# A change to a kernel

A Trainium2 kernel in raw Bass. Each change is traced through the code before it is run; then its result is given, and at the end why.

## The inputs

From the reference program:

~~~python
D_MODEL = 1024
BATCH = 1
SEQ = 1024
DEPTH = 2
CHUNK = 64
N_EVEN = (DEPTH + 1) // 2
N_ODD = DEPTH // 2
RMS_EPS = 1e-6
L2_EPS = 1e-6
F32 = jnp.float32
BRANCH_WIDTH = D_MODEL // 2
MIX_WIDTH = 2 * BRANCH_WIDTH
GDN_HEAD_DIM = 128
GDN_HEADS = BRANCH_WIDTH // GDN_HEAD_DIM
GDN_CONV = 4
SWA_HEAD_DIM = 64
SWA_Q_HEADS = BRANCH_WIDTH // SWA_HEAD_DIM
SWA_KV_HEADS = SWA_Q_HEADS // 4
SWA_KV_WIDTH = SWA_KV_HEADS * SWA_HEAD_DIM
SWA_WINDOW = 128
SWA_WINDOW_CHUNKS = SWA_WINDOW // CHUNK
REL_BUCKETS = 32
REL_MAX_DIST = SWA_WINDOW
S5_GROUP = 16
S5_GROUPS = BRANCH_WIDTH // S5_GROUP
S5_STATE = 64
RWKV_HEAD_DIM = 64
RWKV_HEADS = BRANCH_WIDTH // RWKV_HEAD_DIM
RWKV_DECAY_LORA = 64
RWKV_A_LORA = 64
RWKV_GN_EPS = 64e-5
RWKV_SHIFT_WIDTH = 3 * BRANCH_WIDTH + RWKV_DECAY_LORA + RWKV_A_LORA
EVEN_SIZES = (3 * BRANCH_WIDTH, GDN_HEADS, GDN_HEADS, BRANCH_WIDTH, BRANCH_WIDTH, SWA_KV_WIDTH, SWA_KV_WIDTH, BRANCH_WIDTH)
EVEN_COLS = sum(EVEN_SIZES)
~~~

The reference program's inputs, by name, type and shape:

~~~text
x: float32 [1, 1024, 1024]
even_norm: float32 [1, 1024]
even_w_in: float32 [1, 1024, 3336]
gdn_conv_w: float32 [1, 4, 1536]
gdn_a_log: float32 [1, 4]
gdn_dt_bias: float32 [1, 4]
gdn_out_norm: float32 [1, 128]
swa_q_norm: float32 [1, 64]
swa_k_norm: float32 [1, 64]
swa_sinks: float32 [1, 8]
even_w_out: float32 [1, 1024, 1024]
rel_bias: float32 [32, 8]
odd_norm: float32 [1, 1024]
odd_w_in: float32 [1, 1024, 3200]
s5_lambda_re: float32 [1, 32, 64]
s5_lambda_im: float32 [1, 32, 64]
s5_log_step: float32 [1, 32]
s5_b_re: float32 [1, 32, 64, 16]
s5_b_im: float32 [1, 32, 64, 16]
s5_c_re: float32 [1, 32, 16, 64]
s5_c_im: float32 [1, 32, 16, 64]
s5_d: float32 [1, 512]
s5_w_glu: float32 [1, 512, 1024]
rwkv_mu: float32 [1, 1664]
rwkv_w0: float32 [1, 512]
rwkv_w2: float32 [1, 64, 512]
rwkv_a0: float32 [1, 512]
rwkv_a2: float32 [1, 64, 512]
rwkv_k_k: float32 [1, 512]
rwkv_k_a: float32 [1, 512]
rwkv_r_k: float32 [1, 8, 64]
rwkv_ln_w: float32 [1, 512]
rwkv_ln_b: float32 [1, 512]
odd_w_out: float32 [1, 1024, 1024]
~~~

## The kernel

This version passes the check below. Parts that the changes do not touch are left out, as marked.

~~~python
from contextlib import ExitStack
import math
import numpy as np
import concourse.bass as bass
from concourse import mybir
F32 = mybir.dt.float32
F32R = mybir.dt.float32r
I32 = mybir.dt.int32
ALU = mybir.AluOpType
ACT = mybir.ActivationFunctionType
AX = mybir.AxisListType.X
D, T, P = 1024, 1024, 128
KT = D // P
NT = T // P
W = D // 2
WB = W // P
# ... lines 17 to 23 left out
NEG = -1.0e30
# ... lines 25 to 34 left out
def constants():
    c = np.zeros((P, C_ALL), np.float32)
    j, i = np.arange(P)[:, None], np.arange(P)[None, :]
    c[:, C_ID:C_ID + P] = j == i
    c[:, C_ONE:C_ONE + P] = 1
    c[:, C_ONE2:C_ONE2 + P] = j // 64 == i // 64
    for m in range(2):
        c[:, C_M4 + 256 * m:C_M4 + 256 * m + P] = j <= i
# ... lines 43 to 49 stand in the diff
    bucket = (rel > 0) * half + np.where(n < exact, n, np.minimum(large, half - 1))
    c[bucket, C_HOT + np.arange(191)] = 1
    c[:, C_START:C_START + T] = np.arange(T) % P != 0
    c[:, C_SUM + 31] = 1
    c[:64, C_SUM2 + 31] = 1
    c[64:, C_SUM2 + 32] = 1
    c[:, C_PARAM], c[:, C_PARAM + 1] = 1, 1
    for at, n, scale, eps in ((0, 8, 1, 64 * RMS_EPS), (8, 2, 1 / 64, RMS_EPS), (10, 4, 128, 128 * L2_EPS), (14, 4, 1, L2_EPS)):
# ... lines 58 to 61 left out
class Core:
    def __init__(self, nc, ctx):
        self.nc, self.ctx = nc, ctx
        self.n_sem = 0
        self.taken = []
# ... lines 67 to 71 left out
        self.ps = ctx.enter_context(nc.psum_tensor("banks", [P, 8, 512], F32))
    def sem(self, name):
        handle = self.nc.alloc_semaphore(name=name)
        self.n_sem += 1
        self.taken.append(handle)
        return handle
    def end_part(self):
        with self.nc.Block() as block:
            @block.gpsimd
            def _(pool):
                for handle in self.taken:
                    pool.sem_clear(handle)
        for handle in self.taken:
            self.nc.release_semaphore(handle)
        self.taken = []
    def rounded(self, name, col, shape):
        t = self.nc.alloc_sbuf_tensor_at(name, [P, int(np.prod(shape))], F32R, offset=self.base + 4 * col)
# ... lines 89 to 92 left out
    def at(self, col, shape, rows=(0, P)):
        n = int(np.prod(shape))
        (lo, area), = [(lo, area) for lo, hi, area in self.areas if lo <= col and col + n <= hi]
        v = area[rows[0]:rows[1], col - lo:col - lo + n]
        if len(shape) == 1:
            return v
        names = "abcd"[:len(shape)]
        return v.rearrange(f"p ({' '.join(names)}) -> p {' '.join(names)}", **{x: s for x, s in zip(names[1:], shape[1:])})
A_CST = 0
A_MISC = 3200
A_BIG = 4224
A_F = [20608 + 4096 * i for i in range(7)]
A_T = 49280
AREAS = (("constants", A_CST, A_BIG), ("big", A_BIG, A_F[0]), ("features", A_F[0], A_T), ("temporaries", A_T, 53168))
class Chain:
    def __init__(self, eng, sem):
        self.eng, self.sem, self.n = eng, sem, 0
    def __call__(self, ins):
        self.n += 1
        ins.then_inc(self.sem, 1)
        self.eng.wait_ge(self.sem, self.n)
def bc(ap, n):
    p, a = ap.shape
    return ap.rearrange("p (a o) -> p a o", o=1).to_broadcast([p, a, n])
# ... lines 117 to 120 left out
def norm_transpose(co, tag, src, gain):
# ... lines 122 to 124 left out
    junk = co.at(A_T, (D,))
    tmp = [co.at(A_T + 1024 + 512 * i, (4, P)) for i in range(2)]
    gn = co.at(A_MISC, (KT,))
    ss, sd, rs = (co.at(A_MISC + 8 + 8 * i, (NT,)) for i in range(3))
    ident = co.at(A_CST + C_ID, (P,))
    loaded = [co.sem(f"{tag}_loaded{i}") for i in range(4)]
    gained, summed, squared, rooted, inverted, scaled, turned, gained_x, high, low = (
        co.sem(f"{tag}_{x}") for x in ("gain", "summed", "squared", "rooted", "inverted", "scaled", "turned", "gained_x", "high", "low"))
    part = lambda x, n: x[:, 4 * (n % 2):4 * (n % 2) + 4, (n // 2) * P:(n // 2 + 1) * P]
    with nc.Block() as block:
        @block.sync
        def _(sp):
            for i in range(NT):
                if i >= 4:
                    sp.wait_ge(turned, 2 * (i - 3))
                sp.dma_start(ring[i % 4], src[i * P:(i + 1) * P, :]).then_inc(loaded[i % 4], 16)
                if i == 0:
                    sp.dma_start(gn, gain.rearrange("(k p) -> p k", p=P)).then_inc(gained, 16)
        @block.scalar
        def _(act):
# ... lines 145 to 155 stand in the diff
                    high_part(2 * i - 2)
                    high_part(2 * i - 1)
            high_part(2 * NT - 2)
            high_part(2 * NT - 1)
        @block.vector
        def _(dve):
            def gained_part(n):
                dve.wait_ge(turned, n + 1)
                if n >= 2:
                    dve.wait_ge(low, n - 1)
                nc.vector.tensor_tensor(tmp[n % 2], co.ps[:, n % 8, :].rearrange("p (k t) -> p k t", t=P),
                                        bc(gn[:, 4 * (n % 2):4 * (n % 2) + 4], P), ALU.mult).then_inc(gained_x, 1)
            dve.wait_ge(gained, 16)
# ... lines 169 to 180 stand in the diff
        @block.gpsimd
        def _(pool):
            for n in range(2 * NT):
                pool.wait_ge(high, n + 1)
                nc.gpsimd.tensor_tensor(part(xl, n), tmp[n % 2], part(xh, n).bitcast(F32), ALU.subtract).then_inc(low, 1)
        @block.tensor
        def _(pe):
            for i in range(NT):
                pe.wait_ge(scaled, i + 1)
                for h in range(2):
# ... lines 191 to 196 left out
                    last.then_inc(turned, 1)
def project(co, tag, w, blocks, conv_w=None, small=None, mu=None):
# ... lines 199 to 204 left out
    raw = [co.at(A_T + RAW * i, (RAW,)) for i in range(2)]
    tmp = [co.at(A_F[5] + 7168, (T,)), co.at(A_T + 2 * RAW, (T,))]
    cw = co.at(A_MISC + 64, (12, 4))
    mus = co.at(A_MISC + 64, (13,))
    wsmall = co.at(A_MISC + 128, (KT * 8,))
    sh, sl = co.small_parts
    loaded = [co.sem(f"{tag}_w{i}") for i in range(NW)]
    spilled = [co.sem(f"{tag}_spilled{i}") for i in range(2)]
    cw_in, small_in, cw_half, high, low, small_high, small_low, multiplied, evacuated, convolved, tanhed, finished, small_done, small_out, pads, dch = (
        co.sem(f"{tag}_{x}") for x in ("cw_in", "small_in", "cw_half", "high", "low", "small_high", "small_low", "multiplied", "evacuated", "convolved",
                                       "tanhed", "finished", "small_done", "small_out", "pads", "dch"))
    NB = len(blocks)
    slot_no, conv_no, post_no, gate_no = {}, {}, {}, {}
    for n, (_, kind, _) in enumerate(blocks):
        for kinds, no in ((("conv", "shift", "gate"), slot_no), (("conv", "shift"), conv_no), (("conv", "gate"), post_no), (("gate",), gate_no)):
            if kind in kinds:
# ... lines 221 to 223 left out
    with nc.Block() as block:
        @block.sync
        def _(sp):
            if small is not None:
                sp.dma_start(wsmall.rearrange("p (k n) -> p k n", k=KT), w[:, small[0]:small[0] + small[1]].rearrange("(k p) n -> p k n", p=P)).then_inc(small_in, 16)
            for n, (col, _, _) in enumerate(blocks):
# ... lines 230 to 238 left out
        def _(pe):
            for n in range(NB):
# ... lines 241 to 243 left out
                for h in range(2):
                    hs = slice(h * 512, (h + 1) * 512)
# ... lines 246 to 249 left out
            if small is not None:
                pe.wait_ge(small_low, 1)
                for t in range(NT):
                    ts_ = slice(t * P, (t + 1) * P)
# ... lines 254 to 268 left out
        def _(act):
# ... lines 270 to 282 left out
            for n, (_, kind, dst) in enumerate(blocks):
# ... lines 284 to 290 left out
                nc.scalar.activation(out.rearrange("p (h t) -> p h t", h=2), co.ps[:, 2 * (n % 2):2 * (n % 2) + 2, :], ACT.Copy,
                                     scale=0.5 if kind == "gate" else 1.0).then_inc(evacuated, 1)
# ... lines 293 to 296 left out
                if n in post_no:
# ... lines 298 to 302 left out
                    nc.scalar.activation(tmp[post_no[n] % 2], out if kind == "gate" else dst, ACT.Tanh).then_inc(tanhed, 1)
# ... lines 304 to 341 left out
def norm_blocks(co, tag, items, params, fetch=()):
    nc = co.nc
    R = 32
    sq = [co.at(A_T + 1024 * i, (T,)) for i in range(3)]
    rows = co.at(A_T + 2048, (T,), (0, R))
# ... lines 347 to 349 left out
    hot = co.hot_r[0:R, :]
    pairs = co.pairs_r[0:R, :, :]
    N = len(items)
    paired, squared, summed, rooted, inverted, high_r, low_r, spread, normed, gated, fetched = (co.sem(f"{tag}_{x}") for x in (
# ... lines 354 to 356 left out
    with nc.Block() as block:
        if fetch:
            @block.sync
            def _(sp):
                for dst, src in fetch:
                    sp.dma_start(dst, src).then_inc(fetched, 16)
                sp.wait_ge(fetched, 16 * len(fetch))
        @block.scalar
        def _(act):
# ... lines 366 to 370 left out
            for h in range(2):
                nc.scalar.activation(rows[:, hs[h]], co.ps[0:R, h, :], ACT.Sqrt, bias=eps, scale=scale).then_inc(rooted, 1)
            for h in range(2):
                act.wait_ge(inverted, h + 1)
                nc.scalar.activation(high[:, hs[h]], rows[:, hs[h]], ACT.Copy).then_inc(high_r, 1)
        @block.gpsimd
        def _(pool):
# ... lines 378 to 380 left out
            for h in range(2):
                pool.wait_ge(high_r, h + 1)
                nc.gpsimd.tensor_tensor(low[:, hs[h]], rows[:, hs[h]], high[:, hs[h]].bitcast(F32), ALU.subtract).then_inc(low_r, 1)
# ... lines 384 to 404 left out
        def _(dve):
            nc.vector.tensor_copy(co.pairs_r[0:R, :, :].rearrange("p i (m c) -> p (i m) c", c=64), bc(co.at(A_CST + C_ID, (10,), (0, R)), 64)).then_inc(paired, 1)
            for h in range(2):
                dve.wait_ge(rooted, h + 1)
                nc.vector.reciprocal(rows[:, hs[h]], rows[:, hs[h]]).then_inc(inverted, 1)
# ... lines 410 to 415 left out
def invert(co, tag, store, xv_at, nl_at, yy_at):
# ... lines 417 to 422 left out
    L = len(LEVELS)
    steps = L - 1
    masked, first, began, ymade, ycopied, zmade, updated = (
        co.sem(f"{tag}_{x}") for x in ("masked", "first", "began", "ymade", "ycopied", "zmade", "updated"))
# ... lines 427 to 516 left out
def gdn_gates(co, a_log, dt_bias):
# ... lines 518 to 526 left out
    loaded, on_act, on_dve, on_pe, dch = (co.sem(f"gate_{x}") for x in ("loaded", "on_act", "on_dve", "on_pe", "dch"))
    with nc.Block() as block:
        @block.sync
        def _(sp):
            sp.dma_start(dtb, dt_bias.rearrange("(o h) -> o h", o=1).to_broadcast([P, HG])).then_inc(loaded, 16)
            sp.dma_start(alog, a_log.rearrange("(o h) -> o h", o=1).to_broadcast([P, HG])).then_inc(loaded, 16)
        @block.scalar
        def _(act):
            act.wait_ge(loaded, 32)
            nc.scalar.activation(v3(beta), ba[:, :, 0:HG], ACT.Tanh, scale=0.5).then_inc(on_act, 1)
            nc.scalar.activation(alog, alog, ACT.Exp).then_inc(on_act, 1)
            act.wait_ge(on_dve, 1)
            nc.scalar.activation(t2, t1, ACT.Abs).then_inc(on_act, 1)
            act.wait_ge(on_act, 3)
            nc.scalar.activation(t2, t2, ACT.Exp, scale=-1.0).then_inc(on_act, 1)
            act.wait_ge(on_dve, 2)
            nc.scalar.activation(t2, t2, ACT.Ln).then_inc(on_act, 1)
            act.wait_ge(on_dve, 4)
            nc.scalar.activation(egc, gc, ACT.Exp).then_inc(on_act, 1)
            nc.scalar.activation(egl, egl, ACT.Exp).then_inc(on_act, 1)
            nc.scalar.activation(ktl, t1, ACT.Exp).then_inc(on_act, 1)
        @block.vector
        def _(dve):
            link = Chain(dve, dch)
            dve.wait_ge(loaded, 32)
            nc.vector.tensor_tensor(v3(t1), ba[:, :, HG:2 * HG], per_head(dtb), ALU.add).then_inc(on_dve, 1)
            dve.wait_ge(on_act, 4)
            link(nc.vector.tensor_scalar(beta, beta, 0.5, 0.5, ALU.mult, ALU.add))
            nc.vector.tensor_scalar(t2, t2, 1.0, None, ALU.add).then_inc(on_dve, 1)
            dve.wait_ge(on_act, 5)
            dve.wait_ge(on_dve, 2)
            link(nc.vector.scalar_tensor_tensor(g, t1, 0.0, t2, ALU.max, ALU.add))
            nc.vector.scalar_tensor_tensor(v3(g), v3(g), -1.0, per_head(alog), ALU.mult, ALU.mult).then_inc(on_dve, 1)
            dve.wait_ge(on_pe, 2)
            link(nc.vector.tensor_copy(gc, co.ps[:, 0, 0:N]))
            link(nc.vector.tensor_copy(egl, co.ps[:, 1, 0:N]))
            nc.vector.tensor_tensor(t1, egl, gc, ALU.subtract).then_inc(on_dve, 1)
            dve.wait_ge(on_act, 6)
            link(nc.vector.scalar_tensor_tensor(nbe, beta, -1.0, egc, ALU.mult, ALU.mult))
        @block.tensor
        def _(pe):
            pe.wait_ge(on_dve, 3)
            nc.tensor.matmul(co.ps[:, 0, 0:N], co.at(A_CST + C_UT0, (P,)), g, start=True, stop=True).then_inc(on_pe, 1)
            nc.tensor.matmul(co.ps[:, 1, 0:N], co.at(A_CST + C_ONE, (P,)), g, start=True, stop=True).then_inc(on_pe, 1)
def gdn_chunks(co):
# ... lines 572 to 581 left out
    products, clipped, decayed, grown, masked, qkd, n_made, q_scaled, turned, k_out, v_out, dch = (
        co.sem(f"gdn_{x}") for x in ("products", "clipped", "decayed", "grown", "masked", "qkd", "n_made", "q_scaled", "turned", "k_out", "v_out", "dch"))
    with nc.Block() as block:
        @block.tensor
        def _(pe):
            for c in range(NT):
# ... lines 588 to 606 left out
                last.then_inc(turned, 1)
        @block.vector
        def _(dve):
            link = Chain(dve, dch)
            for c in range(NT):
# ... lines 612 to 619 left out
                dve.wait_ge(turned, c + 1)
# ... lines 621 to 640 left out
        def _(pool):
            for c in range(NT):
                ct = slice(c * P, (c + 1) * P)
# ... lines 644 to 651 left out
def dt2(co):
    return co.at(A_T + 2560, (HG, P))
def store_slot(co, i):
    return co.at(A_BIG, (NT * HG, 4, P))[:, :, i, :]
def gdn_state(co):
# ... lines 657 to 659 left out
    egl, nbe = co.at(A_MISC + 256 + 32 * 5, (NT * HG,)), co.at(A_MISC + 256 + 32 * 6, (NT * HG,))
    S, R, VN = (co.at(A_T + 512 * i, (HG, P)) for i in range(3))
    bank = lambda b, pair: co.ps[:, 2 * b + pair, 0:256].rearrange("p (h t) -> p h t", h=2)
    zeroed, ks, resid, vn_made, vn_out, outs, o_out, updated = (
        co.sem(f"gds_{x}") for x in ("zeroed", "ks", "resid", "vn_made", "vn_out", "outs", "o_out", "updated"))
    with nc.Block() as block:
# ... lines 666 to 669 left out
        def _(pe):
            pe.wait_ge(zeroed, 1)
            for c in range(NT):
                ct = slice(c * P, (c + 1) * P)
# ... lines 674 to 732 left out
def swa_prepare(co, rel_bias, sinks):
    nc = co.nc
    qh, kd, vw, bias, bias0 = swa_views(co)
    qb, kb, vbp = co.at(A_F[3], (WB, T)), co.at(A_F[4] + 1088, (T,)), co.at(A_F[4], (T + 64,))
# ... lines 737 to 743 stand in the diff
            for h in range(2):
                eng.dma_start(qh[:, :, 2 * b + h, :], qb[64 * h:64 * h + 64, b, :].rearrange("p (n t) -> p n t", t=64)).then_inc(moved, 16)
    with nc.Block() as block:
        @block.sync
        def _(sp):
# ... lines 749 to 755 stand in the diff
            nc.gpsimd.memset(kd[:, :, 0:64], 0.0).then_inc(padded, 1)
            nc.gpsimd.memset(vbp[:, 0:64], 0.0).then_inc(padded, 1)
# ... lines 758 to 767 stand in the diff
                last = nc.tensor.transpose(co.ps[:, 2 + n // 4, (n % 4) * P:(n % 4 + 1) * P], vbp[:, 64 * n:64 * n + P], co.at(A_CST + C_ID, (P,)))
            last.then_inc(turned, 1)
        @block.scalar
        def _(act):
            move(act, (2, 3))
            for h in range(2):
                act.dma_start(sink[64 * h:64 * h + 64, :], sinks.rearrange("(o b h) -> h o b", o=1, h=2)[h].to_broadcast([64, WB])).then_inc(moved, 16)
            act.wait_ge(turned, 1)
            nc.scalar.activation(vw.rearrange("p (b n) d -> p b (n d)", b=4), co.ps[:, 2:6, :], ACT.Copy).then_inc(vout, 1)
# ... lines 777 to 791 stand in the diff
    vw = co.at(A_BIG + 8192 + 2176, (16, P))
    bias = co.at(A_BIG + 8192 + 2176 + 2048, (WB, P))
    bias0 = co.at(A_BIG + 8192 + 2176 + 2048 + 512, (WB, P))
    return qh, kd, vw, bias, bias0
def swa_attend(co, zb):
    nc = co.nc
    qh, kd, vw, bias, bias0 = swa_views(co)
    sink = co.at(A_MISC + 564, (WB,))
    ident = co.at(A_CST + C_ID, (P,))
    C = 2
    sc = [co.at(A_T + 1024 * i, (C * WB, P)) for i in range(3)]
    pt = [co.at(A_BIG + 13440 + 1024 * i, (C * WB, P)) for i in range(2)]
    mx, es, sm = ([co.at(A_MISC + 600 + 32 * i + 8 * j, (C * WB,)) for i in range(3)] for j in range(3))
    steps = T // 64 // C
    scored, shifted, powered, normed, turned, pt_out, mixed, gated, dch = (
        co.sem(f"swa_{x}") for x in ("scored", "shifted", "powered", "normed", "turned", "pt_out", "mixed", "gated", "dch"))
    banks = lambda b: co.ps[:, b:b + C, :].rearrange("p c (h t) -> p (c h) t", h=WB)
    of_chunks = lambda v: v.rearrange("p (c h) -> p c h", c=C)
    sink_c = sink.rearrange("p (o h) -> p o h", o=1).to_broadcast([P, C, WB])
    with nc.Block() as block:
        @block.tensor
        def _(pe):
            def scores(n):
                if n >= 2:
                    pe.wait_ge(shifted, n - 1)
                for c in range(C):
                    for b in range(WB):
                        m = C * n + c
                        last = nc.tensor.matmul(banks(C * (n % 2))[:, WB * c + b, :], qh[:, m, 2 * b:2 * b + 2, :].rearrange("p h t -> p (h t)"),
                                                kd[:, b // 2, 64 * m:64 * m + P], start=True, stop=True)
                last.then_inc(scored, 1)
# ... lines 823 to 836 stand in the diff
                for c in range(C):
                    for b in range(WB):
                        for h in range(2):
                            at = 64 * (WB * c + b)
                            last = nc.tensor.matmul(co.ps[64 * h:64 * h + 64, 6 + n % 2, at:at + 64],
# ... lines 842 to 845 left out
        def _(dve):
            link = Chain(dve, dch)
# ... lines 848 to 851 left out
            def first(n):
                i = n % 3
                dve.wait_ge(scored, n + 1)
                if n >= 3:
                    dve.wait_ge(turned, n - 2)
                if n == 0:
                    link(nc.vector.tensor_tensor(sc[i][:, 0:WB, :], banks(0)[:, 0:WB, :], bias0, ALU.add))
                    link(nc.vector.tensor_tensor(sc[i][:, WB:2 * WB, :], banks(0)[:, WB:2 * WB, :], bias, ALU.add))
                else:
                    link(nc.vector.tensor_tensor(sc[i].rearrange("p (c h) t -> p c (h t)", c=C), co.ps[:, C * (n % 2):C * (n % 2) + C, :],
                                                 bias.rearrange("p (o h) t -> p o (h t)", o=1).to_broadcast([P, C, WB * P]), ALU.add))
# ... lines 863 to 867 left out
            for n in range(steps):
                i = n % 3
                if n + 1 < steps:
# ... lines 871 to 878 left out
            gate(steps - 1)
        @block.scalar
        def _(act):
# ... lines 882 to 886 left out
            for n in range(steps):
                if n + 1 < steps:
                    power(n + 1)
                act.wait_ge(turned, n + 1)
# ... lines 891 to 893 left out
def project_out(co, tag, w, mixed, hi_at, lo_at, res, dst, stored):
# ... lines 895 to 898 left out
    rr = [co.at(A_T + 1024 * i, (D,)) for i in range(3)]
    loaded = [co.sem(f"{tag}_w{i}") for i in range(3)]
    resin = [co.sem(f"{tag}_r{i}") for i in range(3)]
    high_w, high_m, low_w, low_m, multiplied, added = (co.sem(f"{tag}_{x}") for x in ("high_w", "high_m", "low_w", "low_m", "multiplied", "added"))
# ... lines 903 to 955 left out
def start(co, cst):
    nc = co.nc
    loaded, set_ = co.sem("constants"), co.sem("epsilons")
    co.xt = [co.rounded(f"xt_{n}", A_BIG + 8192 * i, (KT, T)) for i, n in enumerate(("hi", "lo"))]
    co.w_parts = [[co.rounded(f"w_{n}{i}", A_F[5] + 3072 + 2048 * m + 1024 * i, (KT, P)) for i in range(2)] for m, n in enumerate(("hi", "lo"))]
    co.small_parts = [co.rounded(f"wsmall_{n}", A_MISC + 704 + 64 * i, (KT, 8)) for i, n in enumerate(("hi", "lo"))]
    co.row_parts = [co.rounded(f"rows_{n}", A_T + 1024 * i, (T,)) for i, n in enumerate(("hi", "lo"))]
    co.hot_r = co.rounded("one_hot", A_MISC + 832, (32,))
    co.pairs_r = co.rounded("pairs", A_T + 3072, (5, P))
    rounded_ident = co.sem("rounded_ident")
    co.eps_at = {RMS_EPS: A_MISC + 568, GN_EPS: A_MISC + 569, 128 * L2_EPS: A_MISC + 570, 64 * RMS_EPS: A_MISC + 571}
# ... lines 967 to 979 left out
def load_columns(co, tag, pairs):
    nc = co.nc
    loaded = co.sem(f"{tag}_loaded")
    with nc.Block() as block:
        @block.sync
        def _(sp):
            for dst, src in pairs:
                sp.dma_start(dst, src).then_inc(loaded, 16)
            sp.wait_ge(loaded, 16 * len(pairs))
def even_layer(co, a, x, dst):
# ... lines 990 to 997 left out
    zg = nc.dram_tensor("even_gates", (2 * WB, P, T), F32, kind="Internal").ap()
# ... lines 999 to 1002 left out
    project(co, "ep", a["even_w_in"][0], blocks, conv_w=a["gdn_conv_w"][0],
            small=(EVEN["beta"], 2 * HG, co.at(A_MISC + 192, (NT, 2 * HG))))
    qn, kn, on = (co.at(A_MISC + 560 + i, (1,)) for i in range(3))
# ... lines 1006 to 1018 left out
    project_out(co, "eout", a["even_w_out"][0], v + zb,
                [A_F[0] + 1024 * k for k in range(KT)], [A_F[2] + 1024 * k for k in range(KT)], x, dst, [co.sem(f"eout_stored{i}") for i in range(3)])
# ... lines 1021 to 1024 left out
TP2 = float(np.float32(np.floor((TWO_PI - TP1) * 2 ** 21) / 2 ** 21))
# ... lines 1026 to 1035 left out
class S5:
    def __init__(self, co):
# ... lines 1038 to 1043 left out
        self.ck = [co.at(A_F[4] + 1024, (NPAIR, 9, SCH)), co.at(A_T, (NPAIR, 9, SCH))]
        self.bp = [co.at(A_F[4] + 1024, (NPAIR, 8, SCH)), co.at(A_T, (NPAIR, 8, SCH))]
        t = A_T + 2304
# ... lines 1047 to 1050 left out
        self.braw = [co.at(B + 12288 + 256 * i, (NPAIR, SCH)) for i in range(2)]
        self.cnat = [co.at(B + 12288 + 512 + 512 * i, (4, 2, SP)) for i in range(2)]
        self.small = lambda i: co.at(A_MISC + 192 + 16 * i, (NPAIR,))
        self.kst = co.at(A_F[0], (SG, P), (0, SCH))
def s5_store_u(co, u, u5):
    nc = co.nc
    u2 = co.at(A_BIG + 4096, (WB, SC8, P))
    turned, stored = co.sem("s5u_turned"), co.sem("s5u_stored")
    with nc.Block() as block:
        @block.vector
        def _(dve):
            for b in range(WB):
                nc.vector.tensor_copy(u2[:, b, :, :], u[:, b, :].rearrange("p (c j) -> p j c", j=SC8)).then_inc(turned, 1)
        @block.sync
        def _(sp):
            for b in range(WB):
                sp.wait_ge(turned, b + 1)
                sp.dma_start(u5[b * P:(b + 1) * P, :, :], u2[:, b, :, :]).then_inc(stored, 16)
            sp.wait_ge(stored, 16 * WB)
def s5_tables(co, a, u5, fetch):
# ... lines 1071 to 1077 stand in the diff
        @block.sync
        def _(sp):
            sp.dma_start(lre, a["s5_lambda_re"][0].rearrange("(a g) p -> g p a", g=2)).then_inc(loaded, 16)
# ... lines 1081 to 1090 stand in the diff
            for j in range(SC8):
                sp.dma_start(s.us[16 * j:16 * j + 16, :, :], u5[:, j, :].rearrange("(g c) n -> c g n", c=SCH)).then_inc(uin, 16)
# ... lines 1093 to 1099 stand in the diff
            nc.scalar.activation(mag8, ar, ACT.Exp, scale=8.0).then_inc(on_act, 1)
            act.wait_ge(on_dve, 2)
            nc.scalar.activation(sn, r_, ACT.Sin).then_inc(on_act, 1)
            nc.scalar.activation(cs, t1, ACT.Sin).then_inc(on_act, 1)
            for i in range(2):
                for n in range(4):
                    act.wait_ge(on_pe, 2 + 4 * i + n)
# ... lines 1107 to 1113 stand in the diff
            last.then_inc(on_pe, 1)
            pe.wait_ge(on_dve, 4)
            for i in range(2):
                for n in range(4):
                    if i:
                        pe.wait_ge(taken, n + 1)
                    for m in range(4):
                        last = nc.tensor.transpose(co.ps[:, 4 + n, m * P:(m + 1) * P], s.bp[i][:, 4 * n + m, :, :].rearrange("p j c -> p (j c)"), ident)
                    last.then_inc(on_pe, 1)
        @block.vector
        def _(dve):
            link = Chain(dve, dch)
            tt, ts, stt = nc.vector.tensor_tensor, nc.vector.tensor_scalar, nc.vector.scalar_tensor_tensor
            dve.wait_ge(on_act, 1)
            link(tt(ai, lim, dt, ALU.mult))
            tt(ar, lre, dt, ALU.mult).then_inc(on_dve, 1)
# ... lines 1130 to 1137 left out
            ts(t1, t1, -1.0, math.pi / 2, ALU.mult, ALU.add).then_inc(on_dve, 1)
            dve.wait_ge(on_pe, 1)
# ... lines 1140 to 1143 left out
            dve.wait_ge(on_act, 5)
# ... lines 1145 to 1152 left out
            link(tt(t2, lbim, lim, ALU.mult))
            link(tt(fre, t1, t2, ALU.add))
            link(tt(fre, fre, den, ALU.mult))
            link(tt(t1, lbim, lre, ALU.mult))
            link(tt(t2, n0, lim, ALU.mult))
# ... lines 1158 to 1163 stand in the diff
                link(nc.vector.tensor_copy(s.pw[i][:, :, 1], (lbre, lbim)[i]))
            for m in (1, 2, 4):
                tm = [co.at(A_BIG + 4096 + 64 * i, (NPAIR, m)) for i in range(2)]
                complex_product(nc, link, [x[:, :, m + 1:2 * m + 1] for x in s.pw], [x[:, :, 1:m + 1] for x in s.pw],
                                [x[:, :, m:m + 1].to_broadcast([P, NPAIR, m]) for x in s.pw], tm)
# ... lines 1169 to 1171 left out
            nc.vector.memset(t1, 0.0).then_inc(on_dve, 1)
            wide = lambda x, n: x.rearrange("p a (o c) -> p a o c", o=1).to_broadcast([P, NPAIR, n, SCH])
            deep = lambda x, n: x.rearrange("p a (k o) -> p a k o", o=1).to_broadcast([P, NPAIR, n, SCH])
            tb = [co.at(A_BIG + 4096 + 2048 * i, (NPAIR, 8, SCH)) for i in range(2)]
            complex_product(nc, link, s.bp, [deep(x, 8) for x in s.pwr], [wide(x, 8) for x in s.bb], tb)
            nc.vector.memset(t1, 0.0).then_inc(on_dve, 1)
            dve.wait_ge(on_pe, 9)
            dve.wait_ge(on_dve, 4)
            tc_ = [co.at(A_BIG + 2304 * i, (NPAIR, 9, SCH)) for i in range(2)]
            complex_product(nc, link, s.ck, [deep(x, 9) for x in s.pw], [wide(x, 9) for x in s.cc], tc_)
            ts(s.ck[1], s.ck[1], -1.0, None, ALU.mult).then_inc(on_dve, 1)
            dve.wait_ge(on_dve, 5)
            nc.vector.memset(t1, 0.0).then_inc(on_dve, 1)
# ... lines 1185 to 1190 left out
def s5_toeplitz(co):
    nc = co.nc
    s = S5(co)
    made, taken, zeroed, placed, dch = (co.sem(f"s5k_{x}") for x in ("made", "taken", "zeroed", "placed", "dch"))
    u0, u1, n0, n1, t1, t2 = (s.small(i) for i in (19, 20, 21, 22, 17, 18))
    with nc.Block() as block:
        @block.vector
        def _(dve):
            link = Chain(dve, dch)
            for i, v in enumerate((1.0, 0.0)):
# ... lines 1201 to 1211 left out
        def _(pe):
            for n in range(4):
                for m in range(4):
                    for g in range(2):
                        a, rows = 4 * n + m, slice(64 * g, 64 * g + 64)
                        for i in range(2):
                            last = nc.tensor.matmul(co.ps[0:SCH, 2 * n + g, m * P:(m + 1) * P], s.bb[i][rows, a, :],
                                                    s.ck[i][rows, a, 0:8, :], start=i == 0, stop=i == 1)
                last.then_inc(made, 1)
        @block.scalar
        def _(act):
            kst = s.kst.rearrange("p (n m g) t -> p n m g t", n=4, g=2)
            for n in range(4):
                act.wait_ge(made, n + 1)
                for g in range(2):
                    nc.scalar.activation(kst[:, n, :, g, :], co.ps[0:SCH, 2 * n + g, :].rearrange("p (m t) -> p m t", m=4), ACT.Copy).then_inc(taken, 1)
        @block.sync
        def _(sp):
            sp.wait_ge(zeroed, 1)
            sp.wait_ge(taken, 8)
# ... lines 1232 to 1234 left out
def s5_scan(co, y5):
# ... lines 1236 to 1240 left out
    fed, ready, made, taken, stored, dch = (co.sem(f"s5s_{x}") for x in ("fed", "ready", "made", "taken", "stored", "dch"))
    with nc.Block() as block:
        @block.tensor
        def _(pe):
# ... lines 1245 to 1252 left out
            for n in range(4):
                pe.wait_ge(ready, n + 1)
                for g in range(2):
                    for m in range(4):
                        a, rows = 4 * n + m, slice(64 * g, 64 * g + 64)
                        out = co.ps[:, 4 * g + n, m * P:(m + 1) * P]
                        nc.tensor.matmul(out, s.toep[:, 2 * a + g, :], s.us[:, 2 * a + g, :], start=True, stop=False)
                        for i in range(2):
                            last = nc.tensor.matmul(out[:, 1:P], s.ck[i][rows, a, 1:9, :].rearrange("p k c -> p (k c)"),
# ... lines 1262 to 1264 left out
        def _(dve):
# ... lines 1266 to 1270 left out
            for n in range(4):
                flat = lambda x: x[:, 4 * n:4 * n + 4, :].rearrange("p a c -> p (a c)")
                er, ei, hr, hi = flat(s.rot[0]), flat(s.rot[1]), flat(s.h[0]), flat(s.h[1])
                re, im = co.ps[:, n, :], co.ps[:, 4 + n, :]
# ... lines 1275 to 1287 left out
        def _(act):
            us = s.us.rearrange("p (n m g) t -> p n m g t", n=4, g=2)
            for n in range(4):
                for g in range(2):
                    act.wait_ge(made, 2 * n + g + 1)
                    nc.scalar.activation(us[:, n, :, g, :], co.ps[:, 4 * g + n, :].rearrange("p (m t) -> p m t", m=4), ACT.Copy).then_inc(taken, 1)
        @block.sync
        def _(sp):
            sp.wait_ge(taken, 8)
# ... lines 1297 to 1299 left out
def s5_glu(co, d_skip, w_glu, u5, y5, zc):
# ... lines 1301 to 1307 left out
    loaded, cubed, tanhed, gelu, made_a, tanh_b, gated, dch = (
        co.sem(f"glu_{x}") for x in ("loaded", "cubed", "tanhed", "gelu", "made", "tanh_b", "gated", "dch"))
    block_loaded, wloaded = ([co.sem(f"glu_{n}{b}") for b in range(WB)] for n in ("loaded", "wloaded"))
# ... lines 1311 to 1384 left out
def r7_start(co, a):
    nc = co.nc
    x = R7(co, 0)
    loaded, done, hd = co.sem("r7_loaded"), co.sem("r7_tanh"), co.sem("r7_halved")
    col = lambda ap: ap.rearrange("(b p) -> p b", p=P)
    with nc.Block() as block:
        @block.sync
        def _(sp):
            for n, src in (("w0", col(a["rwkv_w0"][0])), ("a0", col(a["rwkv_a0"][0])), ("k_k", col(a["rwkv_k_k"][0])), ("k_a", col(a["rwkv_k_a"][0])),
                           ("r_k", a["rwkv_r_k"][0].rearrange("(b h) d -> (h d) b", h=2)), ("ln_w", col(a["rwkv_ln_w"][0])), ("ln_b", col(a["rwkv_ln_b"][0]))):
                sp.dma_start(x.cols[n], src).then_inc(loaded, 16)
# ... lines 1396 to 1405 left out
def r7_features(co, half, w2, a2):
# ... lines 1407 to 1409 left out
    loaded, made, tanhed, formed, rk, bonus, bout, dch = (co.sem(f"r7f{half}_{y}") for y in ("loaded", "made", "tanhed", "formed", "rk", "bonus", "bout", "dch"))
    with nc.Block() as block:
# ... lines 1412 to 1416 left out
        def _(pe):
            pe.wait_ge(loaded, 32)
            for j in range(2):
# ... lines 1420 to 1422 left out
                for h in range(2):
                    for part in range(2):
                        rows = slice(64 * part, 64 * part + 64)
# ... lines 1426 to 1433 left out
        def _(act):
            for j in range(2):
                act.wait_ge(made, j + 1)
                for part, (out, bias) in enumerate(((x.lw[j], "w0"), (x.b[:, j, :], "a0"))):
                    nc.scalar.activation(out, co.ps[:, 2 * part:2 * part + 2, :].rearrange("p h t -> p (h t)"), ACT.Tanh, bias=c_(bias, j), scale=0.5).then_inc(tanhed, 1)
# ... lines 1439 to 1454 left out
def r7_decay(co, half):
    nc = co.nc
    x = R7(co, half)
    summed, centred, shifted, expd, rated, used, sc, scd, dch = (co.sem(f"r7d{half}_{y}") for y in ("summed", "centred", "shifted", "expd", "rated", "used", "sc", "scd", "dch"))
# ... lines 1459 to 1461 left out
    with nc.Block() as block:
        @block.vector
        def _(dve):
            link = Chain(dve, dch)
            tt = nc.vector.tensor_tensor
            for j in range(2):
# ... lines 1468 to 1472 left out
                tt(v3(x.t[4 * j + 3]), g, g[:, :, P // 2 - 1:P // 2].to_broadcast([P, NT, P]), ALU.subtract).then_inc(centred, 1)
# ... lines 1474 to 1495 left out
def r7_pairs(co, half):
# ... lines 1497 to 1500 left out
    zeroed, made, kept = (co.sem(f"r7p{half}_{y}") for y in ("zeroed", "made", "kept"))
    with nc.Block() as block:
# ... lines 1503 to 1507 left out
        def _(pe):
            for c in range(NT):
                ct = slice(c * P, (c + 1) * P)
                for h in range(4):
                    n = 4 * c + h
                    j, rows = h // 2, slice(64 * (h % 2), 64 * (h % 2) + 64)
# ... lines 1514 to 1520 left out
        def _(dve):
            link = Chain(dve, co.sem(f"r7p{half}_cleared"))
# ... lines 1523 to 1528 left out
def r7_state(co, half, gates):
# ... lines 1530 to 1535 left out
    R = [co.at(A_T + 1792 + P * j, (P,)) for j in range(2)]
    SA = [co.at(A_T + 2048 + P * j, (P,)) for j in range(2)]
    zeroed, turned, tok_out, rs, r_out, solved, sa_out, ys, y_out, grown, added, updated = (
        co.sem(f"r7s{half}_{y}") for y in ("zeroed", "turned", "tok_out", "rs", "r_out", "solved", "sa_out", "ys", "y_out", "grown", "added", "updated"))
    bank = lambda b, j: co.ps[:, 2 * b + j, 0:P]
    gates_in = co.sem(f"r7s{half}_gates_in")
    with nc.Block() as block:
# ... lines 1543 to 1552 left out
        def _(pe):
            pe.wait_ge(zeroed, 2)
            def turn(c):
                for j in range(2):
# ... lines 1557 to 1560 left out
                    last.then_inc(turned, 1)
# ... lines 1562 to 1613 left out
        def _(act):
            def take(c):
                for j in range(2):
                    act.wait_ge(turned, 2 * c + j + 1)
# ... lines 1618 to 1633 left out
def r7_finish(co, half):
# ... lines 1635 to 1641 left out
    summed, rooted, normed, turned, mapped, done, dch = (co.sem(f"r7n{half}_{y_}") for y_ in ("summed", "rooted", "normed", "turned", "mapped", "done", "dch"))
    c_ = lambda n, j: x.cols[n][:, x.b0 + j:x.b0 + j + 1]
    with nc.Block() as block:
# ... lines 1645 to 1660 left out
        def _(act):
            act.wait_ge(summed, 1)
            nc.scalar.activation(rs, var, ACT.Sqrt, bias=co.at(co.eps_at[GN_EPS], (1,)), scale=1.0 / 64).then_inc(rooted, 1)
            for j in range(2):
                act.wait_ge(turned, j + 1)
                nc.scalar.activation(yt[j], co.ps[:, 2 * j:2 * j + 2, :].rearrange("p h t -> p (h t)"), ACT.Identity, bias=c_("ln_b", j), scale=c_("ln_w", j)).then_inc(mapped, 1)
        @block.tensor
        def _(pe):
            pe.wait_ge(normed, 1)
            for j in range(2):
                for c in range(NT):
                    last = nc.tensor.transpose(co.ps[:, 2 * j + c // 4, (c % 4) * P:(c % 4 + 1) * P], x.kk[:, j, c * P:(c + 1) * P], ident)
                last.then_inc(turned, 1)
# ... lines 1674 to 1687 left out
    s5_tables(co, a, u5, fetch=[(zc[b], zg[b]) for b in range(WB)])
# ... lines 1689 to 1712 left out
        co = Core(nc, ctx)
# ... lines 1714 to 1730 left out
~~~

## The check

Each version is built for the chip and then run in the instruction-level simulator with its race detector on. The run must end, and the outputs must be finite and agree with the reference within bounds. A version can fail by a data race, a semaphore race, a deadlock, NaN or inf, wrong values, a read of memory that it has not written, or a refusal by the build. The simulator fills memory that was never written with NaN and refuses most reads of bytes that still belong to an earlier tile.

## Change 1, to the kernel above

~~~diff
--- before.py
+++ after.py
@@ -43,7 +43,7 @@
         c[:, C_M4 + 256 * m + P:C_M4 + 256 * m + 2 * P] = j < i
     for n, s in enumerate(LEVELS):
         c[:, C_LEV + P * n:C_LEV + P * (n + 1)] = (j // (2 * s) == i // (2 * s)) & (j % (2 * s) < s) & (i % (2 * s) >= s)
-    rel = 63 - np.arange(191)
+    rel = np.arange(191) - 127
     half, exact = 16, 8
     n = np.abs(rel)
     large = exact + (np.log(np.maximum(n, 1) / exact) / np.log(128 / exact) * (half - exact)).astype(np.int32)
@@ -145,11 +145,15 @@
             def high_part(n):
                 act.wait_ge(gained_x, n + 1)
                 nc.scalar.activation(part(xh, n), tmp[n % 2], ACT.Copy).then_inc(high, 1)
-            for i in range(NT):
+            def square(i):
                 act.wait_ge(loaded[i % 4], 16 * (i // 4 + 1))
                 if i:
                     act.wait_ge(summed, i)
                 nc.scalar.activation(junk, ring[i % 4], ACT.Square, accum_out=ss[:, i:i + 1]).then_inc(summed, 1)
+            square(0)
+            for i in range(NT):
+                if i + 1 < NT:
+                    square(i + 1)
                 act.wait_ge(squared, i + 1)
                 nc.scalar.activation(sd[:, i:i + 1], ss[:, i:i + 1], ACT.Sqrt).then_inc(rooted, 1)
                 if i:
@@ -169,12 +173,13 @@
             for i in range(NT):
                 dve.wait_ge(summed, i + 1)
                 nc.vector.tensor_scalar(ss[:, i:i + 1], ss[:, i:i + 1], 1.0 / D, RMS_EPS, ALU.mult, ALU.add).then_inc(squared, 1)
+                if i:
+                    gained_part(2 * i - 2)
                 dve.wait_ge(rooted, i + 1)
                 nc.vector.reciprocal(rs[:, i:i + 1], sd[:, i:i + 1]).then_inc(inverted, 1)
                 dve.wait_ge(inverted, i + 1)
                 nc.vector.tensor_scalar(ring[i % 4], ring[i % 4], rs[:, i:i + 1], None, ALU.mult).then_inc(scaled, 1)
                 if i:
-                    gained_part(2 * i - 2)
                     gained_part(2 * i - 1)
             gained_part(2 * NT - 2)
             gained_part(2 * NT - 1)
@@ -737,7 +742,11 @@
     rb = co.at(A_MISC + 576, (8,), (0, 32))
     sink = co.at(A_MISC + 564, (WB,))
     hot = co.at(A_CST + C_HOT, (192,), (0, 32))
-    moved, tabled, padded, hotted, out1, turned, vout = (co.sem(f"swp_{x}") for x in ("moved", "tabled", "padded", "hotted", "out", "turned", "vout"))
+    heads = 2 * WB
+    table = co.at(A_T, (192,), (0, heads))
+    skew = nc.dram_tensor("bias_by_query", (heads, 64 * 192), F32, kind="Internal").ap()
+    moved, tabled, padded, hotted, out1, turned, vout, tabulated, skewed, biased = (co.sem(f"swp_{x}") for x in (
+        "moved", "tabled", "padded", "hotted", "out", "turned", "vout", "tabulated", "skewed", "biased"))
     NC = T // 64
     def move(eng, blocks):
         for b in blocks:
@@ -749,7 +758,13 @@
             sp.dma_start(rb, rel_bias).then_inc(tabled, 16)
             for h in range(2):
                 sp.dma_start(kd[:, h, 64:], kb[64 * h:64 * h + 64, :]).then_inc(moved, 16)
+            sp.wait_ge(tabulated, 1)
+            sp.dma_start(skew.rearrange("a (q x) -> a q x", x=192), table.rearrange("a (o x) -> a o x", o=1).to_broadcast([heads, 64, 192])).then_inc(skewed, 16)
             move(sp, (0, 1))
+            sp.wait_ge(skewed, 16)
+            for h in range(2):
+                slid = skew.rearrange("(b h) z -> h b z", h=2)[h][:, 63:63 + 64 * 191].rearrange("b (q x) -> q b x", x=191)
+                sp.dma_start(bias[64 * h:64 * h + 64, :, :], slid[:, :, 0:P]).then_inc(biased, 16)
             sp.wait_ge(moved, 16 * (2 * WB + 4))
         @block.gpsimd
         def _(pool):
@@ -758,10 +773,7 @@
         @block.tensor
         def _(pe):
             pe.wait_ge(tabled, 16)
-            for j in range(P):
-                for h in range(2):
-                    last = nc.tensor.matmul(co.ps[64 * h:64 * h + 64, j // 64, (j % 64) * 8:(j % 64) * 8 + 8], hot[:, 127 - j:191 - j],
-                                            rb, start=True, stop=True)
+            last = nc.tensor.matmul(co.ps[0:heads, 0, 0:192], rb, hot, start=True, stop=True)
             last.then_inc(hotted, 1)
             pe.wait_ge(padded, 2)
             for n in range(NC):
@@ -777,15 +789,10 @@
         @block.vector
         def _(dve):
             dve.wait_ge(hotted, 1)
-            for h in range(2):
-                rows = slice(64 * h, 64 * h + 64)
-                src = co.ps[rows, 0:2, :].rearrange("p b (j a) -> p (b j) a", a=8)
-                for b in range(WB):
-                    nc.vector.tensor_copy(bias[rows, b, :], src[:, :, 2 * b + h]).then_inc(out1, 1)
-            dve.wait_ge(out1, 8)
-            nc.vector.tensor_copy(bias0, bias).then_inc(out1, 1)
-            dve.wait_ge(out1, 9)
-            nc.vector.memset(bias0[:, :, 0:64], NEG).then_inc(out1, 1)
+            nc.vector.tensor_copy(table, co.ps[0:heads, 0, 0:192]).then_inc(tabulated, 1)
+            dve.wait_ge(biased, 32)
+            nc.vector.memset(bias0[:, :, 0:64], NEG)
+            nc.vector.tensor_copy(bias0[:, :, 64:P], bias[:, :, 64:P]).then_inc(out1, 1)
 def swa_views(co):
     qh = co.at(A_BIG, (16, 8, 64), (0, 64))
     kd = co.at(A_BIG + 8192, (2, T + 64), (0, 64))
@@ -823,14 +830,14 @@
             scores(0)
             scores(1)
             for n in range(steps):
+                if n + 2 < steps:
+                    scores(n + 2)
                 pe.wait_ge(normed, n + 1)
                 if n:
                     pe.wait_ge(pt_out, n)
                 for m in range(C * WB):
                     last = nc.tensor.transpose(banks(4)[:, m, :], sc[n % 3][:, m, :], ident)
                 last.then_inc(turned, 1)
-                if n + 2 < steps:
-                    scores(n + 2)
                 pe.wait_ge(pt_out, n + 1)
                 if n >= 2:
                     pe.wait_ge(gated, n - 1)
@@ -1071,7 +1078,7 @@
     nc = co.nc
     s = S5(co)
     (lre, lim, ls, dt, ar, ai, mag, mag8, sn, cs, lbre, lbim, den, fre, fim, k_, r_, t1, t2, u0, u1, n0, n1) = (s.small(i) for i in range(23))
-    loaded, on_act, on_dve, on_pe, taken, dch, uin = (co.sem(f"s5t_{x}") for x in ("loaded", "on_act", "on_dve", "on_pe", "taken", "dch", "uin"))
+    loaded, b_in, c_in, on_act, on_dve, on_pe, taken, dch, uin = (co.sem(f"s5t_{x}") for x in ("loaded", "b_in", "c_in", "on_act", "on_dve", "on_pe", "taken", "dch", "uin"))
     q_a = lambda ap: ap.rearrange("(a g) p -> (g p) a", g=2)
     ident = co.at(A_CST + C_ID, (P,))
     with nc.Block() as block:
@@ -1081,10 +1088,6 @@
             sp.dma_start(lim, a["s5_lambda_im"][0].rearrange("(a g) p -> g p a", g=2)).then_inc(loaded, 16)
             for g in range(2):
                 sp.dma_start(ls[64 * g:64 * g + 64, :], a["s5_log_step"][0].rearrange("(o a g) -> g o a", o=1, g=2)[g].to_broadcast([64, NPAIR])).then_inc(loaded, 16)
-            for i, name in enumerate(("re", "im")):
-                sp.dma_start(s.braw[i], a[f"s5_b_{name}"][0].rearrange("(a g) p c -> (g p) a c", g=2)).then_inc(loaded, 16)
-                for d in range(2):
-                    sp.dma_start(s.cnat[i][:, :, d, :], a[f"s5_c_{name}"][0].rearrange("g c p -> (g c) p").rearrange("(n q) p -> q n p", q=P)).then_inc(loaded, 16)
             for dst, src in fetch:
                 sp.dma_start(dst, src).then_inc(uin, 16)
             sp.wait_ge(on_dve, 6)
@@ -1093,7 +1096,12 @@
             sp.wait_ge(uin, 16 * (SC8 + len(fetch)))
         @block.scalar
         def _(act):
-            act.wait_ge(loaded, 16 * 10)
+            for i, name in enumerate(("re", "im")):
+                act.dma_start(s.braw[i], a[f"s5_b_{name}"][0].rearrange("(a g) p c -> (g p) a c", g=2)).then_inc(b_in, 16)
+            for i, name in enumerate(("re", "im")):
+                for d in range(2):
+                    act.dma_start(s.cnat[i][:, :, d, :], a[f"s5_c_{name}"][0].rearrange("g c p -> (g c) p").rearrange("(n q) p -> q n p", q=P)).then_inc(c_in, 16)
+            act.wait_ge(loaded, 16 * 4)
             nc.scalar.activation(dt, ls, ACT.Exp).then_inc(on_act, 1)
             act.wait_ge(on_dve, 1)
             nc.scalar.activation(mag, ar, ACT.Exp).then_inc(on_act, 1)
@@ -1107,7 +1115,7 @@
                     nc.scalar.activation(s.bpt[i][:, 4 * n:4 * n + 4, :], co.ps[:, 4 + n, :].rearrange("p (a t) -> p a t", a=4), ACT.Copy).then_inc(taken, 1)
         @block.tensor
         def _(pe):
-            pe.wait_ge(loaded, 16 * 10)
+            pe.wait_ge(c_in, 16 * 4)
             for i in range(2):
                 for n in range(4):
                     last = nc.tensor.transpose(co.ps[:, i, n * P:(n + 1) * P], s.cnat[i][:, n, :, :].rearrange("p d q -> p (d q)"), ident)
@@ -1158,6 +1166,7 @@
             link(tt(fim, t1, t2, ALU.subtract))
             link(tt(fim, fim, den, ALU.mult))
             tmp = [co.at(A_BIG + 4096 + 2304 * 0, (NPAIR, SCH)), co.at(A_BIG + 4096 + 256, (NPAIR, SCH))]
+            dve.wait_ge(b_in, 32)
             complex_product(nc, link, s.bb, [bc(fre, SCH), bc(fim, SCH)], s.braw, tmp)
             for i, v in enumerate((1.0, 0.0)):
                 link(nc.vector.memset(s.pw[i][:, :, 0:1], v))
~~~

### Trace

1. Inventory, in diff order.
   - `constants`: `rel` is reversed, from 63..-127 to -127..63, over 191 columns of C_HOT.
   - `norm_transpose`, ACT: `square(i+1)` now precedes the Sqrt of tile i. This touches `junk`, `ss`, `ring`, `loaded`, `summed`.
   - `norm_transpose`, DVE: `gained_part(2i-2)` moves ahead of the wait on `rooted`.
   - `swa_prepare`: one matmul into bank 0, `table` at A_T, the DRAM tensor `skew`, three new semaphores, and a new build of `bias` and `bias0`.
   - `swa_attend`, PE: `scores(n+2)` moves ahead of the transposes. Banks 0 to 3 and `shifted` are involved.
   - `s5_tables`: the `braw` and `cnat` loads move to ACT's queue under `b_in` and `c_in`, and `loaded` drops to four DMAs.

2. ACT in `norm_transpose`. Can `square(i+1)` wait on something that needs ACT itself later?
   - Trip 0 runs square(0), then square(1) (`loaded[1]` at 16, `summed` at 1), then waits `squared` 1. DVE gives that after `summed` 1.
   - At i=3, square(4) needs `loaded[0]` at 32. SP issues that load after `turned` 2, which is tile 0 on PE, which needs `scaled` 1 from DVE trip 0. DVE trip 0 needs only `rooted` 1, long issued.
   - At i=6, square(7) needs `turned` 8, so tile 3, scaled in DVE trip 3.
   - At i=7 there is no further square. Nothing points forward.

3. DVE in `norm_transpose`, middle trip i=4: `squared` 5, then `gained_part(6)`, which waits `turned` 7 and `low` 5.
   - `low` 5 means Pool finished part 4, which needs `high` 5, so ACT's `high_part(4)` in ACT trip 3.
   - That needs `gained_x` 5, from `gained_part(4)` in DVE trip 3, ahead of DVE's wait on `rooted` 4.
   - ACT trip 3 also issues `high_part(5)`, which needs `gained_part(5)`, at the end of DVE trip 3. That needs `low` 4, so high part 3, in ACT trip 2.
   - ACT trip 4 (square(5), Sqrt 4) therefore starts without DVE trip 4 having passed `gained_part(6)`. Sqrt 4 needs `squared` 5, given before that part.
   - Last trip i=7: parts 12 and 13, then 14 and 15 after the loop, matching ACT's tail. No cycle appears. PE's own bank waits are in left-out lines, but parts are still issued in the same order 0..15.

4. Data in the same function. Does square(i+1) disturb tile i?
   - `ss` column i+1 is a different column from the one DVE rewrites.
   - `junk` is rewritten only after `summed` i+1.
   - `ring[(i+1) % 4]` is not the slot DVE scales, and the scaling of a slot still follows `dve.wait_ge(summed, i + 1)`.
   - `tmp[n % 2]` is still guarded by `low`. These lines close the question.

5. The bias table's index algebra.
   - Old: output row q, key j came from hot column 127-j+q, so rel = 63-(127-j+q) = j-q-64.
   - New: `slid` reads flat 63+191q+x, which equals 192q+(63-q+x). Column 63-q+x has rel 63-q+x-127 = x-q-64, the same.
   - Corners: q=0, x=0 gives column 63. q=63, x=0 gives column 0. q=0, x=127 gives column 190. None reaches column 191.
   - The slice ends at 63+12224 = 12287, inside 12288. The greatest address read is 63+12033+127 = 12223, and all 12288 are written.
   - Heads: old `2 * b + h`, new `"(b h) z -> h b z"` with h=2, the same pairing.

6. The matmul's legality: `rb` is [32, 8] as stationary and `hot` is [32, 192] as moving, so the output is [8, 192] at `co.ps[0:heads, 0, 0:192]`. That is 768 bytes of one bank. Column 191 of `hot` starts at zero and stays finite. PE waits `tabled` 16 for `rb`. The later transposes go to banks 2..5, so DVE's read of bank 0 meets no PE write; the Trainium skill's PSUM page places the conflict at bank and quadrant.

7. The round trip through DRAM. Is each DMA ordered behind its producer?
   - DVE's copy increments `tabulated`, and `sp.wait_ge(tabulated, 1)` precedes the store to `skew`.
   - The source repeats by a zero step in a later dim, partitions stay in dim 0, and the destination names each element once.
   - `sp.wait_ge(skewed, 16)` precedes both reads of `skew`. The DMA page says only the full completion count orders a dependent DMA, and this is the full count.
   - Destination shape is [64, 4, 128] on both sides. `biased` reaches 32 from two DMAs and DVE waits for 32, the total.
   - `moved` is still 2 + 4 on SP and 4 + 2 on ACT, so 12, equal to 2·4+4.
   - Waiting chain: SP's `rb` load, PE, DVE, SP. PE's wait on `padded` comes after the matmul, so nothing circles.

8. Does `table` at A_T clash? In this function `qb`, `kb`, `vbp` lie in A_F and the views in A_BIG. `swa_attend` then overwrites A_T with `sc`, so no result needed there lives in the first 3072 columns. The calling order lies in left-out lines; that the earlier use of A_T is over is a guess.

9. `bias0`. The memset of columns 0:64 has no increment, and the copy fills 64:128.
   - Are they unordered over shared bytes? The columns are disjoint and `bias` is only read.
   - The first reader is `first(0)` in the following Block. Before the change, that reader also had no wait on `out1`, so the Block boundary carried the order. The boundary covers the whole engine, and the later copy sits on the same queue.
   - The waits `out1` 8 and 9 left together with their eight and one increments. No printed wait on `out1` remains.
   - Values equal the old ones: NEG in the first half, bias in the second.

10. `scores(n+2)` moved earlier. Its banks are those of step n, so what says DVE has read them?
   - Inside, `pe.wait_ge(shifted, n - 1)` becomes `shifted` ≥ n+1 for step n+2: steps 0..n are shifted.
   - The bank reads in `first` are wrapped in `link`, so they complete before DVE goes on. The increment of `shifted` is in lines 863 to 867, left out; the name and the wait's count put it after the add in `first`.
   - n=0: scores(2) waits `shifted` 1. The last is scores(7) at n=5, waiting `shifted` 6.
   - Deadlock? `first(n)` needs `scored` n+1, issued two steps before, and `turned` n-2, the transposes of step n-3. Both precede on PE. Transposes use banks 4 and 5, mixes 6 and 7. It holds on the printed lines.

11. `s5_tables`. Loads on `loaded`: `lre`, `lim`, two `ls`, so four, and ACT waits 64. DVE reads `lre` and `lim` behind `on_act` 1, which follows that wait.
   - `cnat`: four DMAs, and PE waits `c_in` 64 before the first transpose.
   - `braw`: two DMAs. DVE waits `b_in` 32 right before the `complex_product` that takes `s.braw`.
   - Could DVE scribble on `braw` while it lands? Before that wait DVE writes only `small` tiles and what it takes from PSUM after `on_pe` 1. Had the latter overlapped `braw`, the old order would have destroyed loaded data too.
   - The late `us` loads follow `on_dve` 6, which follows every use. The fetch DMAs already ran beside these loads.

12. Semaphores rise by three and by two. The total per part cannot be formed from the printed lines, and a release exists in `end_part`.

13. Weighing: no fault found. The riskiest new access is the skewed read of `skew` into `bias`, closed by `sp.wait_ge(skewed, 16)` and `dve.wait_ge(biased, 32)`, with its indices agreeing at every corner. Next comes the earlier `scores(n + 2)`, closed by the wait on `shifted`, whose increment is unseen. The forecast is a pass.

Verdict before the run: it passes the check (chance of passing: 85 in 100).

### Result

The version passed the check.

## Why change 1 passed

A near version read memory that it had not written, or went out of bounds:

~~~text
RuntimeError: Attempt to read data for sbuf tensor one_hot_63 (id: 20) accessed memory that's potentially conflicting with
  - constants_49 (line 70, 
~~~

From that version to this one:

~~~diff
--- before.py
+++ after.py
@@ -744,5 +744,5 @@
     hot = co.at(A_CST + C_HOT, (192,), (0, 32))
     heads = 2 * WB
-    table = co.at(A_MISC + 704, (192,), (0, heads))
+    table = co.at(A_T, (192,), (0, heads))
     skew = nc.dram_tensor("bias_by_query", (heads, 64 * 192), F32, kind="Internal").ap()
     moved, tabled, padded, hotted, out1, turned, vout, tabulated, skewed, biased = (co.sem(f"swp_{x}") for x in (
~~~

The easiest place to break was the address of `table`, since several tensors lie over the same SBUF columns under other names. The line that keeps it right is `table = co.at(A_T, (192,), (0, heads))`.

The near version used `A_MISC + 704`, so the DVE copy into `table` filled columns A_MISC+704 to A_MISC+895 on 8 partitions. `co.small_parts` covers A_MISC+704 to 831, and `co.hot_r` ("one_hot", 32 columns at `A_MISC + 832`) covers 832 to 863. Table columns 128 to 159 therefore land inside `one_hot`. A_MISC belongs to the "constants" area, which matches the message: a read of `one_hot_63` conflicting with `constants_49`. The reader is likely `hot = co.hot_r[0:R, :]` in `norm_blocks`; the printed part of that function never refills it. The message is cut before it names the write.

At A_T the table covers the first 192 temporaries. The rounded tensor there is `co.row_parts[0]`. It looks like scratch: `norm_blocks` writes its `high` by the Copy that increments `high_r`, though the line binding `high` is left out. `pairs` starts at A_T+3072, clear of the table.

The rule, that most reads of bytes since written through another tensor are refused, comes from the message and the stated check; the overlap comes from the code. On a chip `one_hot` would likely hold bias values (not run).

The trace in hindsight. The forecast was right. Step 8 decided the placement of `table`, but only partly: it argued from `sc` overwriting A_T and did not list the tensors made by `co.rounded`, where the near version failed. `row_parts` and `pairs` also lie in the temporaries and went unchecked. Steps 5 and 7 cover the skewed read and recount correctly: greatest address 12223, `moved` 12, `biased` 32.

Step 10 guessed where `shifted` is incremented, step 3 left PE's bank waits unseen, step 8 guessed the calling order, step 9 took the Block boundary as an order, and step 11 leaned on unseen DVE lines. The pass settles these doubts for the simulator only.

To carry over. When a change places a new scratch tile at a raw column, compare its whole range with every tensor allocated over that area under another name, and check which of those are not rewritten before their next read.
